# A change to a kernel

A Trainium2 kernel in Tile. Each change is traced through the code before it is run; then its result is given, and at the end why.

## The inputs

From the reference program:

~~~python
D_MODEL = 1024
BATCH = 1
SEQ = 1024
DEPTH = 2
GRID_W = 64
CTX_LEN = 256
HEAD_DIM = 64
N_Q_HEADS = 8
N_KV_HEADS = 2
Q_PER_KV = N_Q_HEADS // N_KV_HEADS
ATTN_WIDTH = N_Q_HEADS * HEAD_DIM
KV_WIDTH = N_KV_HEADS * HEAD_DIM
N_FOURIER_GROUPS = 8
FOURIER_GROUP_DIM = 64
FOURIER_WIDTH = N_FOURIER_GROUPS * FOURIER_GROUP_DIM
MIX_WIDTH = ATTN_WIDTH + FOURIER_WIDTH
IN_WIDTH = ATTN_WIDTH + 2 * KV_WIDTH + FOURIER_WIDTH
WINDOW = 128
BLOCK = 128
FFN_HIDDEN = -(-8 * D_MODEL // (3 * 256)) * 256
ROPE_THETA = 10000.0
ROPE_PAIRS_PER_AXIS = HEAD_DIM // 4
RMS_EPS = 1e-6
N_MOD = 6
NEG_INF = -1e30
kernel_name = 'hybrid_fourier_windowed_gqa_dit_block'
_drawn_inputs = setup_inputs
def setup_inputs(seed: int = 0) -> dict:
    key = jax.random.key(seed)
    ks = jax.random.split(key, 17)
    f32 = jnp.float32
    D = D_MODEL
    def nrm(k, shape, s):
        return jax.random.normal(k, shape, f32) * s
    return {
        'x': nrm(ks[0], (BATCH, SEQ, D), 1.0),
        'c': nrm(ks[1], (BATCH, D), 1.0),
        'ctx': nrm(ks[2], (BATCH, CTX_LEN, D), 1.0),
        'c_ctx': nrm(ks[3], (D,), 1.0),
        'w_ada': nrm(ks[4], (DEPTH, D, N_MOD * D), 0.5 * D ** -0.5),
        'b_ada': nrm(ks[5], (DEPTH, N_MOD * D), 0.02),
        'norm_pre_mix': 1.0 + nrm(ks[6], (DEPTH, D), 0.05),
        'norm_post_mix': 1.0 + nrm(ks[7], (DEPTH, D), 0.05),
        'norm_pre_ffn': 1.0 + nrm(ks[8], (DEPTH, D), 0.05),
        'norm_post_ffn': 1.0 + nrm(ks[9], (DEPTH, D), 0.05),
        'w_in': nrm(ks[10], (DEPTH, D, IN_WIDTH), D ** -0.5),
        'w_out': nrm(ks[11], (DEPTH, MIX_WIDTH, D), MIX_WIDTH ** -0.5),
        'w_fourier': nrm(ks[12], (DEPTH, N_FOURIER_GROUPS, FOURIER_GROUP_DIM, FOURIER_GROUP_DIM), FOURIER_GROUP_DIM ** -0.5),
        'sink': nrm(ks[13], (DEPTH, N_Q_HEADS), 0.5),
        'w_gate': nrm(ks[14], (DEPTH, D, FFN_HIDDEN), D ** -0.5),
        'w_up': nrm(ks[15], (DEPTH, D, FFN_HIDDEN), D ** -0.5),
        'w_down': nrm(ks[16], (DEPTH, FFN_HIDDEN, D), FFN_HIDDEN ** -0.5),
    }
def setup_inputs(seed=0):
    import zlib
    import numpy as np
    out = dict(_drawn_inputs(seed))
    spreads = {}
    factors = {'norm_pre_mix': 2.73, 'norm_post_mix': 2.752, 'norm_post_ffn': 2.807, 'sink': 64.0}
    for name, (base, spread) in spreads.items():
        noise = np.random.default_rng([zlib.crc32(name.encode()), seed]).standard_normal(out[name].shape)
        drawn = base * np.exp(spread * noise) if base else spread * noise
        out[name] = __import__('jax').numpy.asarray(drawn.astype(out[name].dtype))
    for name, factor in factors.items():
        out[name] = (out[name] * factor).astype(out[name].dtype)
    return out
~~~

## The kernel

This version passes the check below. Parts that the changes do not touch are left out, as marked.

~~~python
# ... lines 1 to 3 stand in the diff
import concourse.tile as tile
from concourse import mybir
from concourse.bass_utils import run_bass_kernel_spmd
F32 = mybir.dt.float32
F32R = mybir.dt.float32r
BF16 = mybir.dt.bfloat16
AF = mybir.ActivationFunctionType
ALU = mybir.AluOpType
AX = mybir.AxisListType
L = 2
P = 128
D = 1024
KD = D // P
S = 1024
C = 256
T = C + S
BW = 640
HD = 64
NB = S // P
HID = 2816
KH_ = HID // P
CHUNKS = [(0, 8), (8, 15), (15, 22)]
EPS = 1e-6
NEG = -1e30
ID0, ON0, CC0, SS0, SEL0, ML0, MR0, NCONST = 0, 128, 256, 384, 512, 514, 642, 770
def constants():
# ... lines 30 to 52 left out
    rope = np.zeros((P, 2, S), f32)
    for p in range(P):
        rope[p, 0] = cos[(p % HD) // 2]
        rope[p, 1] = sin[(p % HD) // 2] * (-1.0 if p % 2 == 0 else 1.0)
# ... lines 57 to 69 left out
def layout(inputs):
# ... lines 71 to 77 left out
    b = a["b_ada"].reshape(L, 3, 2, 4, 2, P)
    o["bada"] = b.transpose(5, 0, 1, 3, 4, 2).reshape(P, L, 48)
    g = np.stack([a[n] for n in ("norm_pre_mix", "norm_post_mix", "norm_pre_ffn", "norm_post_ffn")], axis=1)
    o["gain"] = g.reshape(L, 4, KD, P).transpose(3, 0, 1, 2)
    w = a["w_in"].reshape(L, KD, P, 10, P)
    w = w[:, :, :, [4, 5, 0, 1, 2, 3, 6, 7, 8, 9], :]
    o["win"] = w.transpose(0, 3, 2, 1, 4).reshape(L, 10, P, 1024)
    for n, m in (("w_out", KD), ("w_gate", KH_), ("w_up", KH_)):
        o[n.replace("_", "")] = a[n].reshape(L, KD, P, m, P).transpose(0, 3, 2, 1, 4).reshape(L, m, P, 1024)
    o["wdown"] = a["w_down"].reshape(L, KH_, P, KD, P).transpose(0, 3, 2, 1, 4).reshape(L, KD, P, HID)
    w = np.zeros((L, P, 4, P), np.float32)
    f = a["w_fourier"].reshape(L, 4, 2, HD, HD)
    for b in range(2):
        s = slice(HD * b, HD * b + HD)
        w[:, s, :, s] = f[:, :, b].transpose(0, 2, 1, 3)
    o["wfour"] = w
    o["sink"] = np.broadcast_to(a["sink"][None], (P, L, 8))
    return o
def mix(*parts):
    live = [[g, 0, n] for g, n in parts]
    while live:
        p = min(live, key=lambda e: (e[1] + 0.5) / e[2])
        p[1] += 1
        if next(p[0], StopIteration) is StopIteration:
            live.remove(p)
def run(*gens):
# ... lines 104 to 109 stand in the diff
        nc = self.nc
        (one, self.raw, self.hi, self.lo, self.tmp, self.rp, self.qsp, self.sm,
         self.sc, self.ps) = pools
        self.X = one.tile([P, KD, T], F32, name="X")
# ... lines 114 to 127 stand in the diff
        self.ALT = self.A[:, 1024:1536]
        self.cst = one.tile([P, NCONST - 2 * P], F32, name="cst")
        self.bf = one.tile([P, 3 * P], BF16, name="bf")
        self.cT = one.tile([P, KD, 32], F32, name="cT")
        cin = one.tile([P, KD, 2], F32, name="cin")
# ... lines 133 to 140 stand in the diff
        nc.sync.dma_start(cin[:], io["cin"])
        nc.sync.dma_start(self.cst[:], io["const"][:, 0:ML0])
        nc.sync.dma_start(self.gain[:], io["gain"])
        nc.sync.dma_start(self.bada[:], io["bada"])
        nc.sync.dma_start(self.sink[:], io["sink"])
        msk = self.tmp.tile([P, 2 * P], F32, tag="t", name="msk")
# ... lines 147 to 158 stand in the diff
            r.append((a, min(b, C), 1))
# ... lines 160 to 165 stand in the diff
            h = w // 2
            return t[:, 512 - h:512 + h], [(0, h), (h, w)]
        return t[:, 0:w], [(0, w)]
    def weight(self, src, w=1024):
        nc = self.nc
        raw = self.raw.tile([P, 1024], F32, tag="raw", name="raw")
        nc.sync.dma_start(raw[:, 0:w], src)
        hi = self.hi.tile([P, 1024], F32R, tag="hi", name="hi")
        lo = self.lo.tile([P, 1024], F32R, tag="lo", name="lo")
        nc.scalar.copy(hi[:, 0:w], raw[:, 0:w])
        nc.gpsimd.tensor_tensor(lo[:, 0:w], raw[:, 0:w], hi[:, 0:w].bitcast(F32), op=ALU.subtract)
        return hi, lo
    def gemm(self, ps, parts, w, x, n):
        hi, lo = w
        for k in range(n):
            xh, xl = x(k)
            ks = slice(P * k, P * k + P)
            for i, (wt, xt) in enumerate(((hi, xh), (lo, xh), (hi, xl))):
                for a, b in parts:
                    self.nc.tensor.matmul(ps[:, a:b], wt[:, ks], xt[:, a:b],
# ... lines 186 to 201 stand in the diff
            for f in range(4):
                nc.tensor.matmul(p2[:, 2 * f:2 * f + 2], t[:, P * f:P * f + P],
                                 self.cst[:, SEL0:SEL0 + 2], start=True, stop=True)
            a, u4 = u // 4, u % 4
            ks = slice(2 * u4, 2 * u4 + 2)
            m = self.mod[l][:, a, ks]
            bias = self.bada[:, l, 4 * u:4 * u + 4].rearrange("p (k w) -> p k w", k=2)
            nc.vector.tensor_tensor(m, p2[:].rearrange("p (k w j) -> p k w j", k=2, w=2),
                                    bias.unsqueeze(3).broadcast_to([P, 2, 2, 2]), op=ALU.add)
            def gains(n):
                return self.gain[:, l, n, ks].unsqueeze(2).broadcast_to([P, 2, 2])
            s = self.scl[l]
            if a == 0:
                nc.vector.scalar_tensor_tensor(s[:, 0, ks], m[:, :, 1], 1.0, gains(0), op0=ALU.add, op1=ALU.mult)
            elif a == 1:
                nc.vector.tensor_tensor(s[:, 1, ks], m[:, :, 0], gains(1), op=ALU.mult)
            else:
# ... lines 219 to 244 stand in the diff
            for s0, s1, j in self.segs(a, b):
                c = slice(s0 - a, s1 - a)
                sh = self.mod[l][:, sm, k, sw, j:j + 1]
                nc.vector.scalar_tensor_tensor(t[:, c], self.X[:, k, s0:s1], self.scl[l][:, 2 * which, k, j:j + 1],
                                               r[:, c], op0=ALU.mult, op1=ALU.mult)
                hh, hl = self.H[:, 2 * k, c], self.H[:, 2 * k + 1, c]
# ... lines 251 to 310 stand in the diff
            c = slice(s0 - a, s1 - a)
            if j:
                nc.scalar.copy(dst[:, c], ps[:, c])
                continue
            w = s1 - s0
            p = slice(s0 - C, s1 - C)
            sw = self.tmp.tile([P, BW], F32, tag="t", name="sw")
            nc.vector.stream_shuffle(sw[:, 0:w], ps[:, c], [i ^ 1 for i in range(32)])
            nc.vector.tensor_tensor(dst[:, c], ps[:, c], self.COS[:, p], op=ALU.mult)
            nc.gpsimd.tensor_tensor(sw[:, 0:w], sw[:, 0:w], self.SIN[:, p], op=ALU.mult)
            nc.gpsimd.tensor_tensor(dst[:, c], dst[:, c], sw[:, 0:w], op=ALU.add)
    def attn(self, l, ctx, n):
        nc = self.nc
        q0 = P * n if ctx else C + P * n
        if ctx:
            k0, k1 = 0, 0
        else:
            k0, k1 = max(n - 1, 0), min(n + 2, NB)
        w = P * (k1 - k0)
        kts = [2 + k for k in range(k0, k1)] + [0, 1]
        for g in range(2):
            qs = self.qsp.tile([P, 4, P], F32R, tag="qs", name="qs")
            for o in range(2):
# ... lines 334 to 348 stand in the diff
                        loc = s[:, 512 - w:512]
                        ls = slice(C + P * k0, C + P * k1)
                        nc.tensor.matmul(loc, q, self.KHI[g][:, ls], start=True, stop=False)
                        if n > 0:
                            nc.tensor.matmul(loc[:, 0:P], self.bf[:, 0:P], self.bf[:, P:2 * P], start=False, stop=False)
                        if n < NB - 1:
                            nc.tensor.matmul(loc[:, w - P:w], self.bf[:, 0:P], self.bf[:, 2 * P:3 * P],
                                             start=False, stop=False)
                        nc.tensor.matmul(loc, q, self.KLO[g][:, ls], start=False, stop=True)
                    nc.tensor.matmul(s[:, 512:512 + C], q, self.KHI[g][:, 0:C], start=True, stop=False)
# ... lines 359 to 381 stand in the diff
                    tp = self.ps.tile([P, 512], F32, tag="ps", name="tp")
                    for i in ks:
# ... lines 384 to 408 stand in the diff
    def split(self, hi, lo, src):
        self.nc.scalar.copy(hi, src)
        self.nc.vector.tensor_tensor(lo, src, hi.bitcast(F32), op=ALU.subtract)
    def fourier(self, l):
        nc, X, H = self.nc, self.X, self.H
        nc.sync.dma_start(self.ALT, self.io["alt"])
        wf = self.tmp.tile([P, 512], F32, tag="t", name="wf")
        nc.sync.dma_start(wf[:], self.io["wfour"][l].rearrange("p q d -> p (q d)"))
        for i, c0 in ((0, CC0), (1, SS0)):
            ps = self.ps.tile([P, 512], F32, tag="ps", name="abps")
            nc.tensor.matmul(ps[:], self.cst[:, c0:c0 + P], wf[:], start=True, stop=True)
            nc.scalar.copy(self.AB[:, :, P * i:P * i + P], ps[:].rearrange("p (q d) -> p q d", q=4))
        wcol = self.sm.tile([P, 4, 2], F32, tag="wcol", name="wcol")
        yield
        for p in range(4):
            u = X[:, 4 + p, C:T]
            ot = self.tmp.tile([P, 512], F32, tag="t", name="odd")
            nc.gpsimd.memset(ot[:, 0:1], 0.0)
            nc.vector.tensor_tensor(ot[:, 1:512], u[:, 1:512], u[:, 1023:512:-1], op=ALU.subtract)
            nc.vector.tensor_tensor(u[:, 1:512], u[:, 1:512], u[:, 1023:512:-1], op=ALU.add)
            uc = self.sm.tile([P, 2], F32, tag="uc", name="uc")
            nc.vector.tensor_copy(uc[:, 0:1], u[:, 512:513])
            jk = self.tmp.tile([P, 512], F32, tag="t", name="junk")
            nc.vector.tensor_tensor_reduce(out=jk[:], in0=u[:, 0:512], in1=self.ALT, scale=1.0,
                                           scalar=u[:, 512:513], op0=ALU.mult, op1=ALU.add, accum_out=uc[:, 1:2])
            wp = self.ps.tile([P, 2], F32, tag="ps", name="wps")
# ... lines 435 to 437 left out
                ps = self.ps.tile([P, 512], F32, tag="ps", name="v12")
# ... lines 439 to 443 left out
        for half in range(2):
            tabs = [self.weight(self.io["tabs"][2 * e + half]) for e in range(2)]
            for p in range(4):
                ps = self.ps.tile([P, 512], F32, tag="ps", name="pq")
# ... lines 448 to 458 left out
                nc.vector.scalar_tensor_tensor(t[:], self.ALT[:, h0:h0 + 256], wcol[:, p, 0:1], ps[:, 0:256],
                                               op0=ALU.mult, op1=ALU.add)
                nc.vector.tensor_tensor(u[:, h0:h0 + 256], t[:], ps[:, 256:512], op=ALU.subtract)
                z = 1 if half == 0 else 0
                top = S - h0 - z
                nc.vector.tensor_tensor(u[:, top:top - (256 - z):-1], t[:, z:256], ps[:, 256 + z:512], op=ALU.add)
                if half == 0:
                    nc.vector.tensor_copy(u[:, 512:513], wcol[:, p, 1:2])
                yield
        if l > 0:
            return
        th, tl = self.weight(self.io["tabs"][4])
        for p in range(4):
            u = X[:, 4 + p, 0:C]
            ps = self.ps.tile([P, 512], F32, tag="ps", name="vc")
# ... lines 474 to 477 left out
            self.split(vh, vl, ps[:])
            po = self.ps.tile([P, C], F32, tag="ps", name="fc")
            for e in range(2):
                for j in range(2):
                    vs = slice(256 * j + P * e, 256 * j + P * e + P)
                    tsl = slice(512 * e + 256 * j, 512 * e + 256 * j + 256)
                    for z, (a, b) in enumerate(((vh, th), (vh, tl), (vl, th))):
                        nc.tensor.matmul(po[:], a[:, vs], b[:, tsl], start=(e + j + z == 0),
# ... lines 486 to 572 stand in the diff
    arrays = {**layout(inputs), **constants()}
    arrays = {n: np.ascontiguousarray(arrays[n]) for n in INS}
    nc = bacc.Bacc("TRN2", target_bir_lowering=False, num_devices=1)
# ... lines 576 to 582 stand in the diff
    out = np.asarray(r.results[0]["out"])
# ... lines 584 to 601 stand in the diff
~~~

## The check

Each version is built for the chip and then run in the instruction-level simulator with its race detector on. The run must end, and the outputs must be finite and agree with the reference within bounds. A version can fail by a data race, a semaphore race, a deadlock, NaN or inf, wrong values, a read of memory that it has not written, or a refusal by the build. The simulator fills memory that was never written with NaN and refuses most reads of bytes that still belong to an earlier tile. Tile gives a tile its slot at its first write; tiles of one tag take their slots in the order in which the code first writes them, while other ready work may be reordered; a deadlock over slots is found when the kernel is built.

## Change 1, to the kernel above

~~~diff
--- before.py
+++ after.py
@@ -1,3 +1,4 @@
+from itertools import chain
 import numpy as np
 import concourse.bacc as bacc
 import concourse.bass as bass
@@ -104,6 +105,14 @@
     for g in gens:
         for _ in g:
             pass
+def steps(gen, n):
+    for _ in range(n):
+        next(gen, None)
+def part(gen, n):
+    for _ in range(n):
+        if next(gen, StopIteration) is StopIteration:
+            return
+        yield
 class Net:
     def __init__(self, tc, pools, io):
         self.tc, self.nc, self.io = tc, tc.nc, io
@@ -114,14 +123,15 @@
         self.H = one.tile([P, 16, BW], F32R, name="H")
         self.G = one.tile([P, 16 * BW], F32R, name="G")
         self.A = one.tile([P, 8 * BW], F32, name="A")
-        self.PTX = one.tile([P, 3 * 512], F32R, name="PTX")
+        self.PTX = one.tile([P, 512], F32R, name="PTX")
         g = self.G
         self.KHI = [g[:, T * i:T * i + T] for i in range(2)]
         self.KLO = [g[:, 2 * T + T * i:2 * T + T * i + T] for i in range(2)]
         self.V = g[:, 4 * T:6 * T].rearrange("p (t g d) -> p t g d", g=2, d=P)
         self.PT = [g[:, 6 * T + 512 * i:6 * T + 512 * i + 512] for i in range(5)]
-        self.PT += [self.PTX[:, 512 * i:512 * i + 512] for i in range(3)]
+        self.PT.append(self.PTX[:])
         self.npt = self.npp = 0
+        self.rs = {}
         self.PP = [self.A[:, 2560 + BW * i:2560 + BW * i + BW] for i in range(4)]
         self.COS, self.SIN = self.A[:, 0:S], self.A[:, S:2 * S]
         self.AB = self.A[:, 0:1024].rearrange("p (q c) -> p q c", q=4)
@@ -133,8 +143,7 @@
         self.bada = one.tile([P, L, 48], F32, name="bada")
         self.gain = one.tile([P, L, 4, KD], F32, name="gain")
         self.sink = one.tile([P, L, 8], F32, name="sink")
-        self.sink8 = one.tile([P, L, 8], F32, name="sink8")
-        self.eps = one.tile([P, 1], F32, name="eps")
+        self.mhalf = one.tile([P, 8], F32, name="mhalf")
         self.mod = [one.tile([P, 3, KD, 2, 2], F32, name=f"mod{l}") for l in range(L)]
         self.scl = [one.tile([P, 4, KD, 2], F32, name=f"scl{l}") for l in range(L)]
         self.xs = tc.dram_tile([P, KD, T], F32, name="xs")
@@ -147,12 +156,12 @@
         nc.sync.dma_start(msk[:], io["const"][:, ML0:NCONST])
         self.ident = self.cst[:, ID0:ID0 + P]
         self.ones = self.cst[:, ON0:ON0 + P]
-        nc.vector.memset(self.eps[:], EPS)
+        nc.vector.memset(self.mhalf[:], -0.5)
         nc.gpsimd.memset(self.cT[:], 0.0)
         nc.scalar.activation(self.cT[:, :, 0:2], cin[:], AF.Silu)
         nc.vector.tensor_copy(self.bf[:, 0:P], self.ident)
         nc.vector.tensor_copy(self.bf[:, P:3 * P], msk[:])
-        nc.vector.tensor_scalar(self.sink8[:], self.sink[:], 8.0, None, op0=ALU.mult)
+        nc.vector.tensor_scalar(self.sink[:], self.sink[:], -1.0, None, op0=ALU.mult)
     def segs(self, a, b):
         r = []
         if a < C:
@@ -160,6 +169,14 @@
         if b > C:
             r.append((max(a, C), b, 0))
         return r
+    def regions(self, w, narrow):
+        if not narrow:
+            yield 0, w, *self.psum(w)
+            return
+        h = w // 2 if w > 512 else w
+        for a in range(0, w, h):
+            t = self.ps.tile([P, 512], F32, tag="ps", name="accn")
+            yield a, a + h, t[:, 0:h], [(0, h)]
     def psum(self, w):
         t = self.sc.tile([P, 1024], F32, tag="sc", name="acc")
         if w > 512:
@@ -186,16 +203,28 @@
                                           start=(k == 0 and i == 0), stop=(k == n - 1 and i == 2))
     def ada(self, l, units):
         nc = self.nc
+        todo = [(u, q) for u in units for q in range(4)]
+        raws = []
+        def load():
+            if todo:
+                u, q = todo.pop(0)
+                raw = self.raw.tile([P, 2, 512], F32, tag="raw", name="wada")
+                nc.sync.dma_start(raw[:], self.io["wada"][l, u, q].rearrange("p (k n) -> p k n", k=2))
+                raws.append(raw)
+        load()
+        yield
         for u in units:
             ps = self.ps.tile([P, 512], F32, tag="ps", name="ada")
             for q in range(4):
-                raw = self.raw.tile([P, 2, 512], F32, tag="raw", name="wada")
-                nc.sync.dma_start(raw[:], self.io["wada"][l, u, q].rearrange("p (k n) -> p k n", k=2))
+                load()
+                raw = raws.pop(0)
                 for r in range(2):
                     k = 2 * q + r
                     g = 32 * (k % 4)
                     nc.tensor.matmul(ps[g:g + 32, :], self.cT[:, k, :], raw[:, r, :],
                                      start=(k < 4), stop=(k >= 4))
+                if q < 3:
+                    yield
             t = self.tmp.tile([P, 512], F32, tag="t", name="adat")
             nc.scalar.copy(t[:], ps[:])
             p2 = self.ps.tile([P, 8], F32, tag="ps", name="ada2")
@@ -219,26 +248,50 @@
                 nc.vector.scalar_tensor_tensor(s[:, 2, ks], m[:, :, 0], 1.0, gains(2), op0=ALU.add, op1=ALU.mult)
                 nc.vector.tensor_tensor(s[:, 3, ks], m[:, :, 1], gains(3), op=ALU.mult)
             yield
-    def rstd(self, src, w, eng):
+    def stats(self, src, w, eng, key):
         nc = self.nc
         s = self.rp.tile([P, BW], F32, tag="r", name="ssq")
         for k in range(KD):
             if k == 0:
                 nc.scalar.activation(s[:, 0:w], src(k), AF.Square)
-                continue
-            t = self.tmp.tile([P, BW], F32, tag="t", name="sq")
-            nc.scalar.activation(t[:, 0:w], src(k), AF.Square)
-            eng.tensor_tensor(s[:, 0:w], s[:, 0:w], t[:, 0:w], op=ALU.add)
-        ps, parts = self.psum(w)
-        for a, b in parts:
-            nc.tensor.matmul(ps[:, a:b], self.ones, s[:, a:b], start=True, stop=True)
-        r = self.rp.tile([P, BW], F32, tag="r", name="r")
-        nc.scalar.activation(r[:, 0:w], ps, AF.Sqrt, bias=self.eps[:], scale=1.0 / D)
-        nc.vector.reciprocal(r[:, 0:w], r[:, 0:w])
-        return r
-    def prenorm(self, l, which, a, b, eng):
-        nc = self.nc
-        r = self.rstd(lambda k: self.X[:, k, a:b], b - a, eng)
+            else:
+                t = self.tmp.tile([P, BW], F32, tag="t", name="sq")
+                nc.scalar.activation(t[:, 0:w], src(k), AF.Square)
+                eng.tensor_tensor(s[:, 0:w], s[:, 0:w], t[:, 0:w], op=ALU.add)
+            if k % 2:
+                yield
+        n = w // P
+        ps = self.ps.tile([P, 8], F32, tag="ps", name="nps")
+        for t in range(n):
+            nc.tensor.matmul(ps[:, t:t + 1], s[:, P * t:P * t + P], self.ones[:, 0:1], start=True, stop=True)
+        m = self.sm.tile([P, 8], F32, tag="nm", name="nm")
+        r = self.sm.tile([P, 8], F32, tag="nr", name="nr")
+        e = self.sm.tile([P, 8], F32, tag="ne", name="ne")
+        m, r, e = m[:, 0:n], r[:, 0:n], e[:, 0:n]
+        nc.vector.tensor_scalar(m, ps[:, 0:n], 1.0 / D, EPS, op0=ALU.mult, op1=ALU.add)
+        nc.gpsimd.tensor_tensor(r, m, self.mhalf[:, 0:n], op=ALU.pow)
+        nc.vector.tensor_tensor(e, r, r, op=ALU.mult)
+        nc.vector.tensor_tensor(e, e, m, op=ALU.mult)
+        nc.vector.tensor_scalar(e, e, -0.5, 1.5, op0=ALU.mult, op1=ALU.add)
+        nc.vector.tensor_tensor(r, r, e, op=ALU.mult)
+        self.rs[key] = r
+        yield
+    def spread(self, key, w):
+        nc = self.nc
+        r = self.rs.pop(key)
+        ps = self.sc.tile([P, 1024], F32, tag="sc", name="rps")
+        for t in range(w // P):
+            nc.tensor.matmul(ps[:, P * t:P * t + P], r[:, t:t + 1].broadcast_to([P, P]), self.ident,
+                             start=True, stop=True)
+        rr = self.rp.tile([P, BW], F32, tag="r", name="r")
+        nc.scalar.copy(rr[:, 0:w], ps[:, 0:w])
+        return rr
+    def xstats(self, a, b, eng, key):
+        return self.stats(lambda k: self.X[:, k, a:b], b - a, eng, key)
+    def prenorm(self, l, which, a, b, key):
+        nc = self.nc
+        r = self.spread(key, b - a)
+        yield
         sm, sw = ((0, 0), (1, 1))[which]
         for k in range(KD):
             t = self.tmp.tile([P, BW], F32, tag="t", name="hn")
@@ -251,60 +304,68 @@
                 nc.scalar.activation(hh, t[:, c], AF.Identity, bias=sh)
                 nc.vector.scalar_tensor_tensor(hl, t[:, c], sh, hh.bitcast(F32), op0=ALU.add, op1=ALU.subtract)
             yield
+    def acc(self, a, b):
+        return lambda k: self.A[:, BW * k:BW * k + b - a]
     def postnorm(self, l, which, a, b, eng, done=None):
         nc = self.nc
         w = b - a
-        acc = lambda k: self.A[:, BW * k:BW * k + w]
-        r = self.rstd(acc, w, eng)
+        acc, x = self.acc(a, b), lambda k: self.X[:, k, a:b]
+        mixed, res = (x, acc) if which == 0 else (acc, x)
+        yield from self.stats(mixed, w, eng, "post")
+        r = self.spread("post", w)
         for k in range(KD):
             t = self.tmp.tile([P, BW], F32, tag="t", name="pn")
             for s0, s1, j in self.segs(a, b):
                 c = slice(s0 - a, s1 - a)
-                nc.vector.scalar_tensor_tensor(t[:, c], acc(k)[:, c], self.scl[l][:, 1 + 2 * which, k, j:j + 1],
+                nc.vector.scalar_tensor_tensor(t[:, c], mixed(k)[:, c], self.scl[l][:, 1 + 2 * which, k, j:j + 1],
                                                r[:, c], op0=ALU.mult, op1=ALU.mult)
-            eng.tensor_tensor(self.X[:, k, a:b], self.X[:, k, a:b], t[:, 0:w], op=ALU.add)
+            eng.tensor_tensor(x(k), res(k), t[:, 0:w], op=ALU.add)
             if done:
                 done(k)
             yield
     def hx(self, c0):
         return lambda k: (self.H[:, 2 * k, c0:], self.H[:, 2 * k + 1, c0:])
-    def inproj(self, l, blk):
+    def inproj(self, l, blk, narrow=False):
         nc = self.nc
         b0, b1 = BW * blk, BW * blk + BW
-        for mt in range(10):
+        for mt in ((6, 7, 8, 9, 1, 0, 2, 3, 4, 5), range(10))[blk]:
             a = C if (l == 1 and blk == 0 and mt >= 2) else b0
             w = b1 - a
             wt = self.weight(self.io["win"][l, mt])
-            ps, parts = self.psum(w)
-            self.gemm(ps, parts, wt, self.hx(a - b0), KD)
-            if mt == 0:
-                kr = self.tmp.tile([P, BW], F32, tag="t", name="kr")
-                self.rope(kr[:], ps, a, b1)
-                for g in range(2):
-                    sl = slice(HD * g, HD * g + HD)
-                    hi, lo = self.KHI[g], self.KLO[g]
-                    for h in (g, 1 - g):
-                        nc.scalar.copy(hi[HD * h:HD * h + HD, a:b1], kr[sl, :])
-                    for h in (g, 1 - g):
-                        nc.vector.tensor_tensor(lo[HD * h:HD * h + HD, a:b1], kr[sl, :],
-                                                hi[sl, a:b1].bitcast(F32), op=ALU.subtract)
-            elif mt == 1:
-                vt = self.tmp.tile([P, BW], F32, tag="t", name="vt")
-                nc.scalar.copy(vt[:], ps)
-                for i0, i1 in ((0, 3), (3, 5)):
-                    n = i1 - i0
-                    p2 = self.ps.tile([P, 512], F32, tag="ps", name="vps")
-                    for i in range(i0, i1):
-                        nc.tensor.transpose(p2[:, P * (i - i0):P * (i - i0) + P], vt[:, P * i:P * i + P], self.ident)
-                    src = p2[:, 0:P * n].rearrange("p (t g d) -> p t g d", g=2, d=HD)
-                    v = self.V[:, b0 // P + i0:b0 // P + i1]
-                    nc.scalar.copy(v[:, :, :, 0:HD], src)
-                    nc.vector.tensor_tensor(v[:, :, :, HD:P], src, v[:, :, :, 0:HD].bitcast(F32), op=ALU.subtract)
-            elif mt < 6:
-                self.rope(self.X[:, mt - 2, a:b1], ps, a, b1)
-            else:
-                nc.scalar.copy(self.X[:, mt - 2, a:b1], ps)
-            yield
+            for r0, r1, ps, parts in self.regions(w, narrow and mt >= 2):
+                self.gemm(ps, parts, wt, self.hx(a - b0 + r0), KD)
+                self.evac(mt, ps, a + r0, a + r1)
+            yield
+    def evac(self, mt, ps, a, b):
+        nc = self.nc
+        w = b - a
+        if mt == 0:
+            kr = self.tmp.tile([P, BW], F32, tag="t", name="kr")
+            self.rope(kr, ps, a, b)
+            for g in range(2):
+                sl = slice(HD * g, HD * g + HD)
+                hi, lo = self.KHI[g], self.KLO[g]
+                for h in (g, 1 - g):
+                    nc.scalar.copy(hi[HD * h:HD * h + HD, a:b], kr[sl, 0:w])
+                for h in (g, 1 - g):
+                    nc.vector.tensor_tensor(lo[HD * h:HD * h + HD, a:b], kr[sl, 0:w],
+                                            hi[sl, a:b].bitcast(F32), op=ALU.subtract)
+        elif mt == 1:
+            vt = self.tmp.tile([P, BW], F32, tag="t", name="vt")
+            nc.scalar.copy(vt[:, 0:w], ps)
+            for i0 in range(0, w // P, 4):
+                n = min(4, w // P - i0)
+                p2 = self.ps.tile([P, 512], F32, tag="ps", name="vps")
+                for i in range(n):
+                    nc.tensor.transpose(p2[:, P * i:P * i + P], vt[:, P * (i0 + i):P * (i0 + i) + P], self.ident)
+                src = p2[:, 0:P * n].rearrange("p (t g d) -> p t g d", g=2, d=HD)
+                v = self.V[:, a // P + i0:a // P + i0 + n]
+                nc.scalar.copy(v[:, :, :, 0:HD], src)
+                nc.vector.tensor_tensor(v[:, :, :, HD:P], src, v[:, :, :, 0:HD].bitcast(F32), op=ALU.subtract)
+        elif mt < 6:
+            self.rope(self.X[:, mt - 2, a:b], ps, a, b)
+        else:
+            nc.scalar.copy(self.X[:, mt - 2, a:b], ps)
     def rope(self, dst, ps, a, b):
         nc = self.nc
         for s0, s1, j in self.segs(a, b):
@@ -334,15 +395,14 @@
                 a, b = slice(HD * o, HD * o + HD), slice(HD - HD * o, P - HD * o)
                 src = self.X[a, 2 * g:2 * g + 2, q0:q0 + P]
                 nc.scalar.copy(qs[a, o::2, :], src)
-                nc.vector.tensor_tensor(qs[b, o::2, :], src, qs[a, o::2, :].bitcast(F32), op=ALU.subtract)
+                nc.gpsimd.tensor_tensor(qs[b, o::2, :], src, qs[a, o::2, :].bitcast(F32), op=ALU.subtract)
             mx = self.sm.tile([P, 4], F32, tag="mx", name="mx")
             ng = self.sm.tile([P, 4], F32, tag="ng", name="ng")
             sm = self.sm.tile([P, 4], F32, tag="su", name="su")
-            pv = self.ps.tile([P, 512], F32, tag="ps", name="pv")
             for u in range(2):
+                us = slice(2 * u, 2 * u + 2)
                 pp = []
                 for h in (2 * u, 2 * u + 1):
-                    hd = 4 * g + h
                     s = self.sc.tile([P, 1024], F32, tag="sc", name="score")
                     q = qs[:, h, :]
                     if w:
@@ -359,23 +419,25 @@
                     nc.tensor.matmul(s[:, 512:512 + C], q, self.KLO[g][:, 0:C], start=False, stop=True)
                     sv = s[:, 512 - w:512 + C]
                     hs = slice(h, h + 1)
-                    nc.vector.tensor_reduce(mx[:, hs], sv, axis=AX.X, op=ALU.max)
-                    nc.vector.tensor_scalar(ng[:, hs], mx[:, hs], self.sink8[:, l, hd:hd + 1], -0.125,
-                                            op0=ALU.max, op1=ALU.mult)
                     p = self.PP[self.npp % len(self.PP)]
                     self.npp += 1
                     pp.append(p)
-                    nc.scalar.activation(p[:, 0:w + C], sv, AF.Exp, bias=ng[:, hs], scale=0.125,
-                                         accum_out=sm[:, hs])
-                us = slice(2 * u, 2 * u + 2)
+                    with self.tc.high_priority(offset=0):
+                        nc.vector.tensor_reduce(mx[:, hs], sv, axis=AX.X, op=ALU.max)
+                        nc.vector.scalar_tensor_tensor(ng[:, hs], mx[:, hs], -0.125, self.sink[:, l, 4 * g + h:4 * g + h + 1],
+                                                       op0=ALU.mult, op1=ALU.min)
+                        nc.scalar.activation(p[:, 0:w + C], sv, AF.Exp, bias=ng[:, hs], scale=0.125,
+                                             accum_out=sm[:, hs])
+                sk = self.sink[:, l, 4 * g + 2 * u:4 * g + 2 * u + 2]
                 se = self.sm.tile([P, 2], F32, tag="se", name="se")
-                nc.vector.tensor_tensor(se[:], ng[:, us], self.sink[:, l, 4 * g + 2 * u:4 * g + 2 * u + 2], op=ALU.add)
+                nc.vector.tensor_tensor(se[:], ng[:, us], sk, op=ALU.subtract)
                 nc.scalar.activation(se[:], se[:], AF.Exp)
                 nc.vector.tensor_tensor(se[:], se[:], sm[:, us], op=ALU.add)
                 nc.vector.reciprocal(se[:], se[:])
                 for h in range(2):
                     p = pp[h][:, 0:w + C]
                     nc.gpsimd.tensor_tensor(p, p, se[:, h:h + 1].broadcast_to([P, w + C]), op=ALU.mult)
+                pv = self.ps.tile([P, 256], F32, tag="ps", name="pv")
                 for i0 in range(0, len(kts), 2):
                     ks = range(i0, min(i0 + 2, len(kts)))
                     m = 256 * len(ks)
@@ -384,25 +446,23 @@
                         for h in range(2):
                             o = 256 * (i - i0) + P * h
                             nc.tensor.transpose(tp[:, o:o + P], pp[h][:, P * i:P * i + P], self.ident)
-                    ph, pl = (self.PT[(self.npt + e) % 8] for e in range(2))
+                    ph, pl = (self.PT[(self.npt + e) % 6] for e in range(2))
                     self.npt += 2
                     nc.scalar.copy(ph[:, 0:m], tp[:, 0:m])
                     nc.vector.tensor_tensor(pl[:, 0:m], tp[:, 0:m], ph[:, 0:m].bitcast(F32), op=ALU.subtract)
                     for i in ks:
                         o = 256 * (i - i0)
                         for e, pt in enumerate((ph, pl)):
-                            nc.tensor.matmul(pv[:, 256 * u:256 * u + 256], self.V[:, kts[i], g, :], pt[:, o:o + 256],
+                            nc.tensor.matmul(pv[:], self.V[:, kts[i], g, :], pt[:, o:o + 256],
                                              start=(i == 0 and e == 0), stop=(i == len(kts) - 1 and e == 1))
-                if u == 0:
-                    yield
-            t = self.tmp.tile([P, 512], F32, tag="t", name="pvl")
-            nc.scalar.copy(t[0:HD, :], pv[HD:P, :])
-            for o in range(2):
-                dst = self.X[HD * o:HD * o + HD, 2 * g:2 * g + 2, q0:q0 + P]
-                v = pv[0:HD, :].rearrange("p (m o q) -> p m o q", o=2, q=P)[:, :, o]
-                e = t[0:HD, :].rearrange("p (m o q) -> p m o q", o=2, q=P)[:, :, o]
-                nc.vector.tensor_tensor(dst, v, e, op=ALU.add)
-            yield
+                t = self.tmp.tile([P, 256], F32, tag="t", name="pvl")
+                for o in range(2):
+                    c, os = slice(P * o, P * o + P), slice(HD * o, HD * o + HD)
+                    nc.scalar.copy(t[os, c], pv[HD:P, c])
+                    dst = self.X[os, 2 * g + u, q0:q0 + P]
+                    nc.scalar.copy(dst, pv[0:HD, c])
+                    nc.gpsimd.tensor_tensor(dst, dst, t[os, c], op=ALU.add)
+                yield
     def attns(self, l, blocks):
         for ctx, n in blocks:
             yield from self.attn(l, ctx, n)
@@ -486,87 +546,122 @@
                                          stop=(e == 1 and j == 1 and z == 2))
             nc.scalar.copy(u, po[:])
             yield
-    def outproj(self, l, a, b):
+    def outproj(self, l, a, b, narrow=False):
         nc = self.nc
         w = b - a
         for k in range(KD):
             self.split(self.H[:, 2 * k, 0:w], self.H[:, 2 * k + 1, 0:w], self.X[:, k, a:b])
-        src = self.io["xin"] if l == 0 else self.xs
-        for k in range(KD):
-            nc.sync.dma_start(self.X[:, k, a:b], src[:, k, a:b])
         yield
         for m in range(KD):
             wt = self.weight(self.io["wout"][l, m])
+            for r0, r1, ps, parts in self.regions(w, narrow):
+                self.gemm(ps, parts, wt, self.hx(r0), KD)
+                nc.scalar.copy(self.X[:, m, a + r0:a + r1], ps)
+            yield
+    def residual(self, l, a, b):
+        src = self.io["xin"] if l == 0 else self.xs
+        for k in range(KD):
+            self.nc.sync.dma_start(self.acc(a, b)(k), src[:, k, a:b])
+    def hid(self, w):
+        return lambda i: (self.G[:, BW * 2 * i:BW * 2 * i + w], self.G[:, BW * (2 * i + 1):BW * (2 * i + 1) + w])
+    def ffn_up(self, l, a, b, ci):
+        nc = self.nc
+        w = b - a
+        f0, f1 = CHUNKS[ci]
+        for f in range(f0, f1):
+            wt = self.weight(self.io["wgate"][l, f])
             ps, parts = self.psum(w)
             self.gemm(ps, parts, wt, self.hx(0), KD)
-            nc.scalar.copy(self.A[:, BW * m:BW * m + w], ps)
-            yield
-    def ffn(self, l, a, b, n0=0, n1=3):
+            t = self.tmp.tile([P, BW], F32, tag="t", name="gate")
+            nc.scalar.activation(t[:, 0:w], ps, AF.Silu)
+            yield
+            wt = self.weight(self.io["wup"][l, f])
+            ps, parts = self.psum(w)
+            self.gemm(ps, parts, wt, self.hx(0), KD)
+            nc.vector.tensor_tensor(t[:, 0:w], t[:, 0:w], ps, op=ALU.mult)
+            hh, hl = self.hid(w)(f - f0)
+            self.split(hh, hl, t[:, 0:w])
+            yield
+    def ffn_down(self, l, a, b, ci):
         nc = self.nc
         w = b - a
-        hid = lambda i: (self.G[:, BW * 2 * i:BW * 2 * i + w], self.G[:, BW * (2 * i + 1):BW * (2 * i + 1) + w])
-        for ci in range(n0, n1):
-            f0, f1 = CHUNKS[ci]
-            for f in range(f0, f1):
-                wt = self.weight(self.io["wgate"][l, f])
-                ps, parts = self.psum(w)
-                self.gemm(ps, parts, wt, self.hx(0), KD)
-                t = self.tmp.tile([P, BW], F32, tag="t", name="gate")
-                nc.scalar.activation(t[:, 0:w], ps, AF.Silu)
-                wt = self.weight(self.io["wup"][l, f])
-                ps, parts = self.psum(w)
-                self.gemm(ps, parts, wt, self.hx(0), KD)
-                nc.vector.tensor_tensor(t[:, 0:w], t[:, 0:w], ps, op=ALU.mult)
-                hh, hl = hid(f - f0)
-                self.split(hh, hl, t[:, 0:w])
-                yield
-            n = f1 - f0
-            for m in range(KD):
-                wt = self.weight(self.io["wdown"][l, m, :, P * f0:P * f1], P * n)
-                ps, parts = self.psum(w)
-                self.gemm(ps, parts, wt, hid, n)
-                acc = self.A[:, BW * m:BW * m + w]
-                if ci == 0:
-                    nc.scalar.copy(acc, ps)
+        f0, f1 = CHUNKS[ci]
+        n = f1 - f0
+        for m in range(KD):
+            wt = self.weight(self.io["wdown"][l, m, :, P * f0:P * f1], P * n)
+            ps, parts = self.psum(w)
+            self.gemm(ps, parts, wt, self.hid(w), n)
+            acc = self.acc(a, b)(m)
+            if ci == 0:
+                nc.scalar.copy(acc, ps)
+            else:
+                nc.vector.tensor_tensor(acc, acc, ps, op=ALU.add)
+            yield
+    def program(self):
+        nc = self.nc
+        A, B = (0, BW), (BW, T)
+        for k in range(KD):
+            nc.sync.dma_start(self.X[:, k, 0:BW], self.io["xin"][:, k, 0:BW])
+        ada = self.ada(0, range(12))
+        run(self.xstats(*A, nc.vector, "A"))
+        pre = self.prenorm(0, 0, *A, "A")
+        next(ada), next(pre)
+        for u in range(4):
+            steps(ada, 4)
+            steps(pre, 2)
+        for k in range(KD):
+            nc.sync.dma_start(self.X[:, k, BW:T], self.io["xin"][:, k, BW:T])
+        work = chain(ada)
+        first, side = iter(()), self.xstats(*B, nc.gpsimd, "B")
+        for l in range(L):
+            last = l == L - 1
+            ap = self.inproj(l, 0)
+            mix((part(ap, 4), 4), (first, 13), (part(work, 5), 5))
+            nc.sync.dma_start(self.COS, self.io["rope"][:, 0])
+            nc.sync.dma_start(self.SIN, self.io["rope"][:, 1])
+            mix((ap, 6), (side, 5), (part(work, 8), 8))
+            bp = self.inproj(l, 1, True)
+            run(self.prenorm(l, 0, *B, "B"), part(bp, 2))
+            self.PP = self.PP[0:4]
+            first = ([(True, 0), (True, 1)] if l == 0 else []) + [(False, 0), (False, 1)]
+            mix((bp, 8), (self.attns(l, first), 4 * len(first)), (part(work, 8), 8))
+            self.PP = self.PP[0:4] + [self.A[:, 1920:2560]]
+            blocks = [A, B] if l == 0 else [(C, C + 512), (C + 512, T)]
+            rest = [(False, n) for n in range(2, NB)]
+            run(self.attns(l, rest))
+            mix((self.fourier(l), 18 if l == 0 else 14), (work, 20))
+            run(self.outproj(l, *blocks[0], True))
+            self.residual(l, *blocks[0])
+            side = chain(self.postnorm(l, 0, *blocks[0], nc.vector), self.xstats(*blocks[0], nc.vector, "A"))
+            mix((self.outproj(l, *blocks[1]), 9), (side, 18))
+            self.residual(l, *blocks[1])
+            side = chain(self.postnorm(l, 0, *blocks[1], nc.vector), self.xstats(*blocks[1], nc.vector, "B"))
+            if not last:
+                work = self.ada(l + 1, range(12))
+            run(self.prenorm(l, 1, *blocks[0], "A"))
+            for i, b in enumerate(blocks):
+                def done(k, b=b, last=last):
+                    if last:
+                        nc.sync.dma_start(self.io["out"][:, k, b[0] - C:b[1] - C], self.X[:, k, b[0]:b[1]])
+                    else:
+                        nc.sync.dma_start(self.xs[:, k, b[0]:b[1]], self.X[:, k, b[0]:b[1]])
+                mix((self.ffn_up(l, *b, 0), 16), (side, 18), (part(work, 7), 7))
+                mix((self.ffn_down(l, *b, 0), 8), (part(work, 3), 3))
+                mix((self.ffn_up(l, *b, 1), 14), (part(work, 6), 6))
+                mix((self.ffn_down(l, *b, 1), 8), (part(work, 3), 3))
+                if i == 0:
+                    mix((self.ffn_up(l, *b, 2), 14), (part(work, 6), 6))
+                    side = self.prenorm(l, 1, *blocks[1], "B")
                 else:
-                    nc.vector.tensor_tensor(acc, acc, ps, op=ALU.add)
-                yield
-    def layer(self, l):
-        nc = self.nc
-        A, B = (0, BW), (BW, T)
-        nc.sync.dma_start(self.COS, self.io["rope"][:, 0])
-        nc.sync.dma_start(self.SIN, self.io["rope"][:, 1])
-        run(self.prenorm(l, 0, *A, nc.vector if l == 0 else nc.gpsimd), self.inproj(l, 0))
-        self.PP = self.PP[0:4]
-        run(self.prenorm(l, 0, *B, nc.gpsimd))
-        bp = self.inproj(l, 1)
-        next(bp), next(bp)
-        first = ([(True, 0), (True, 1)] if l == 0 else []) + [(False, 0), (False, 1)]
-        mix((bp, 9), (self.attns(l, first), 4 * len(first)))
-        self.PP = self.PP[0:4] + [self.A[:, 1920:2560]]
-        rest = [(False, n) for n in range(2, NB)]
-        parts = [(self.attns(l, rest), 4 * len(rest)), (self.fourier(l), 18 if l == 0 else 14)]
-        if l == 0:
-            parts.append((self.ada(0, range(4, 12)), 9))
-        mix(*parts)
-        if l == 0:
-            blocks = [A, B]
-        else:
-            blocks = [(C, C + 512), (C + 512, T)]
-        for b in blocks:
-            run(self.outproj(l, *b), self.postnorm(l, 0, *b, nc.gpsimd))
-        for i, b in enumerate(blocks):
-            def done(k, b=b):
-                if l == 0:
-                    nc.sync.dma_start(self.xs[:, k, b[0]:b[1]], self.X[:, k, b[0]:b[1]])
-                else:
-                    nc.sync.dma_start(self.io["out"][:, k, b[0] - C:b[1] - C], self.X[:, k, b[0]:b[1]])
-            run(self.prenorm(l, 1, *b, nc.gpsimd))
-            if l == 0:
-                mix((self.ffn(l, *b), 46), (self.ada(1, range(6 * i, 6 * i + 6)), 7))
+                    side = iter(()) if last else self.xstats(*A, nc.vector, "A")
+                    mix((self.ffn_up(l, *b, 2), 14), (side, 6), (work, 6))
+                    side = iter(()) if last else self.prenorm(l + 1, 0, *A, "A")
+                mix((self.ffn_down(l, *b, 2), 8), (side, 9), (part(work, 3), 3))
+                side = self.postnorm(l, 1, *b, nc.vector, done)
+            if last:
+                run(side)
             else:
-                run(self.ffn(l, *b))
-            run(self.postnorm(l, 1, *b, nc.gpsimd if i == 0 or l == 0 else nc.vector, done))
+                first, side = side, self.xstats(*B, nc.vector, "B")
 INS = ["xin", "cin", "wada", "bada", "gain", "win", "wout", "wgate", "wup", "wdown", "wfour", "sink",
        "const", "rope", "tabs", "alt"]
 def kernel(**inputs):
@@ -576,7 +671,7 @@
     io = {n: nc.dram_tensor("in_" + n, a.shape, mybir.dt.from_np(a.dtype), kind="ExternalInput").ap()
           for n, a in arrays.items()}
     io["out"] = nc.dram_tensor("out", (P, KD, S), F32, kind="ExternalOutput").ap()
-    with tile.TileContext(nc) as tc:
+    with tile.TileContext(nc, schedule_with_timeline_sim=True) as tc:
         build(tc, io)
     nc.finalize()
     r = run_bass_kernel_spmd(nc, [{"in_" + n: a for n, a in arrays.items()}], core_ids=[0])
@@ -584,18 +679,10 @@
     return np.ascontiguousarray(out.transpose(2, 1, 0).reshape(1, S, D))
 def build(tc, io):
     psum = bass.MemoryType.PSUM
-    with (tc.tile_pool(name="one", bufs=1) as one, tc.tile_pool(name="raw", bufs=3) as raw,
+    with (tc.tile_pool(name="one", bufs=1) as one, tc.tile_pool(name="raw", bufs=4) as raw,
           tc.tile_pool(name="hi", bufs=3) as hi, tc.tile_pool(name="lo", bufs=3) as lo,
           tc.tile_pool(name="tmp", bufs=3) as tmp, tc.tile_pool(name="rp", bufs=2) as rp,
           tc.tile_pool(name="qsp", bufs=3) as qsp, tc.tile_pool(name="sm", bufs=4) as sm,
           tc.tile_pool(name="sc", bufs=2, space=psum) as sc, tc.tile_pool(name="ps", bufs=4, space=psum) as ps):
         net = Net(tc, (one, raw, hi, lo, tmp, rp, qsp, sm, sc, ps), io)
-        X = net.X
-        nc = tc.nc
-        for k in range(KD):
-            nc.sync.dma_start(X[:, k, 0:BW], io["xin"][:, k, 0:BW])
-        run(net.ada(0, range(4)))
-        for k in range(KD):
-            nc.sync.dma_start(X[:, k, BW:T], io["xin"][:, k, BW:T])
-        for l in range(L):
-            net.layer(l)
+        net.program()
~~~

### Trace

1. Hunks in order.
- Import `chain`; helpers `steps`, `part`.
- `PTX` shrinks to 512 columns; `PT` has 5+1 = 6 entries; `self.rs` added.
- `sink8` and `eps` removed, `mhalf` [P,8] added; `sink` negated in place.
- `regions`: narrow accumulators from tag "ps".
- `ada`: prefetch on tag "raw", more yields.
- `rstd` becomes `stats` (tags "r", "t", "ps", "nm", "nr", "ne", GpSimd `pow`) and `spread` (tags "sc", "r").
- `postnorm` swaps X and A roles for `which == 0`.
- `inproj`/`evac`: new tile order for block 0.
- `attn`: q low part moved to GpSimd; min with the negated sink; `pv` [P,256] per `u`; `% 6`; new evacuation.
- `outproj` writes X; `residual` loads A; FFN split in two; `program` reschedules everything.
- `schedule_with_timeline_sim=True`; raw `bufs` 3 to 4.

2. SBUF space. PTX frees 2·512·4 = 4096 B; raw gains one slot of 4096 B. New sm tags are 3 × 4 slots × 32 B = 384 B, and `mhalf` replaces two small tiles. Net growth is a few hundred bytes; the full total cannot be formed from the printed lines. PSUM stays 2×2 + 4 = 8 banks.

3. Moved q subtract. `nc.gpsimd.tensor_tensor(qs[b, o::2, :], src, qs[a, o::2, :].bitcast(F32), ...)`. For o=0 both inputs start at partition 0 and the output at 64; for o=1 the inputs are at 64 and the output at 0. Both inputs share a start partition and all operands are SBUF. Can GpSimd write partitions other than those it read? The Trainium skill, "GPSIMD Engine Reference", states that for `tensor_tensor` each core works on its own 16 partitions, which speaks against an output shifted by 64. Whether the builder refuses this form, the Trainium skill does not say. The float32r output on GpSimd has the form of `lo` in `weight`. The partition shift stays open as a build risk.

4. `op=ALU.pow` on GpSimd: operands `m`, `mhalf`, `r` are SBUF, start at partition 0, and `mhalf` is written by `memset` in the constructor. On opcode legality the Trainium skill does not say. The Newton step r·(1.5 − 0.5·m·r²) is correct.

5. `stats`/`spread` arithmetic. `matmul(ps[:, t:t+1], s[:, P*t:P*t+P], ones[:, 0:1])` gives per-token sums on partitions; each matmul is a single start/stop group, so clearing bits leaves earlier columns' data. w=640 gives n=5, w=512 gives n=4, both ≤ 8. In `spread`, out[m,n] = Σ_k r[k,t]·ident[k,n] = r[n,t], as wanted. Each 128-column output lies in one bank (t=4 at column 512). The stride-0 stationary operand is new; its legality is not stated.

6. Sink. With s' = −sink, min(−0.125·mx, s') = −0.125·max(mx, 8·sink), the old value. `ng − sk` = ng + sink. The signs agree.

7. Attention evacuation. Old destination: rows HD·o, plane 2g+m, from column block (m, o), with m = u. New: `X[os, 2*g+u]` from columns `P*o` of the per-u `pv`. The mapping is the same. `dst` and `t[os, c]` both start at HD·o. The first overwrite (u=0) comes after `qs` has copied both planes 2g and 2g+1. `% 6` matches six PT entries. "ps" holds `pv`, `tp` and at most one open `ada` tile: 3 of 4.

8. `ada` progress in layer 0. Yields total 1 + 12·4 = 49. `next(ada)` plus 4×4 steps take 17 (units 0–3), and each `steps(pre, 2)` for k=2u, 2u+1 follows unit u. `part(work, n)` advances n: 5+8+8 = 21, total 38. `(work, 20)` runs to exhaustion beside `fourier`, so units 4–11 are written before `postnorm` reads `scl[:,1]`. For layer 1: 7+3+6+3+6+3 = 28 in i=0, then 7+3+6+3 = 19 gives 47, and `(work, 6)` finishes the rest before `prenorm(l + 1, 0, ...)`.

9. Is X block B overwritten before its statistics? Layer 0: the first mix runs block 0's mt 6–9, writing columns 0:640 only; `xstats(*B)` reads 640:1280. `prenorm B` precedes `bp`. Block A's X has been consumed by `pre` (8 k steps done). No clash.

10. Layer 1 entry, buffer A. `first` is `postnorm(0, 1, B)`, reading `acc` in A over 5+8 = 13 yields. `mix` exhausts it before the COS/SIN loads overwrite A[0:2048], and mt 6–9 need no rope. `xstats B` runs after it. In H, `prenorm(1,0,A)` writes beside `ffn_down(B, 2)`, which reads G and not H. KHI/V in G are written in the second mix, after the last `ffn_down`.

11. `attns(first)` beside `bp`: blocks n=0,1 need keys up to C+384 = 640 and `part(bp, 2)` has already written K and V of block 1. q columns 256:512 are in block A. `rest` runs after `bp` ends. PP[4] = A[1920:2560] overlaps SIN only after the last rope. In layer 1, blk 0, mt≥2: a=256, w=384, not narrow; `hx(256)` covers 384 columns. Narrow w=640 gives two regions of 320, with `parts` (0,320) within `hx(r0)`.

12. Output projection. `outproj` splits X into H before writing X. `residual(blocks[0])` fills A after `fourier` has ended; `postnorm` gives x = res + t. `residual(blocks[1])` is issued after the mix exhausts the first `side`. The second `side` runs beside `ffn_up(b0, 0)`, done before `ffn_down` overwrites A. For i=1 `side` is `postnorm(l,1,b0)`, likewise ended before `ffn_down(b1, 0)`. `prenorm(l,1,b1)` overwrites H only after `ffn_up(b0, 2)`. `xstats(*A)` follows block A's final update. Key "B" is stored before each pop.

13. Slots, tag "t" (3). The `gate` tile is now live across a yield until the `wup` gemm. Side tiles `sq`, `pn` and `adat` are written and read with no yield between, and they depend on nothing issued later. In step with write order, at most one side step (2 `sq`) passes while `gate` holds one slot; the other two turn over freely.

14. Tag "r" (2): `ssq` dies at its matmuls, `r` lives through one norm. After outproj, postnorm's `r`, then `ssq`, then prenorm's `r` each follow a freed slot. Tag "nr" (4): layer 0's "B" result is popped before further stats; in the FFN, "B" is held across no other stats call until `prenorm(l,1,b1)`. Tag "raw" (4): across a yield `ada` holds one prefetched tile whose reader is issued later; weight raws are freed by `hi`/`lo`, which wait only on earlier gemms. Tag "ps": the open `ada` tile across yields leaves three; narrow gemm tiles close within their step, as do `pv`/`tp`. Fourier lines 435–458 are left out.

15. Weighing. Data flow, indices and slot lifetimes close on the printed lines. What stays open is legality at build: the GpSimd subtract with shifted output, GpSimd `pow`, and the broadcast stationary operand, then SBUF space and a scheduler deadlock. None is shown certain. The riskiest data access is A's reuse by COS/SIN over the pending post-FFN accumulator, closed by `mix((part(ap, 4), 4), (first, 13), ...)` exhausting `first` before the rope loads. The forecast is a pass, with a build refusal as the chief alternative.

Verdict before the run: it passes the check (chance of passing: 57 in 100).

### Result

The version passed the check.

## Why change 1 passed

A near version deadlocked:

~~~text
DeadlockException: Deadlock detected!
Tile tp_1872 (needed by I-1873, InstMatmult from kernel.py::436) is waiting for a slot of tag 'ps' of pool 'ps' (bufs=2); all of that tag's slots are held by ada_1787, pv_1835.
Tile qs_2597 (needed by I-2598, InstTensorCopy from kernel.py::386) is waiting for a slot of tag 'qs' (without tag= or offset=, a tile's tag is its name) of pool 'qsp' (bufs=3); all of that tag's slots are held by qs_1999, qs_2171, qs_2371.
Tile score_2129 (needed by I-2130, InstMatmult from kernel.py::401) is waiting for a slot of tag 'sc' of pool 'sc' (bufs=3); all of that tag's slots are held by score_2008, score_2017, score_2120.
[cut]
~~~

From that version to this one (the hunks that bear on the fault; 13 others are left out):

~~~diff
--- before.py
+++ after.py
@@ -672,5 +684,5 @@
           tc.tile_pool(name="tmp", bufs=3) as tmp, tc.tile_pool(name="rp", bufs=2) as rp,
           tc.tile_pool(name="qsp", bufs=3) as qsp, tc.tile_pool(name="sm", bufs=4) as sm,
-          tc.tile_pool(name="sc", bufs=3, space=psum) as sc, tc.tile_pool(name="ps", bufs=2, space=psum) as ps):
+          tc.tile_pool(name="sc", bufs=2, space=psum) as sc, tc.tile_pool(name="ps", bufs=4, space=psum) as ps):
         net = Net(tc, (one, raw, hi, lo, tmp, rp, qsp, sm, sc, ps), io)
         net.program()
~~~

The tightest place is tag "ps". The `ada` accumulator `self.ps.tile([P, 512], F32, tag="ps", name="ada")` now stays open across `if q < 3: yield`, and `part(work, 8)` runs in the same `mix` as `self.attns(l, first)`. Attention needs `pv` and `tp` together: `pv` is written from the first key pair on and is freed only after the last pair, whose `tp` must get a slot meanwhile. That makes three live tiles.

The rule comes from the code and the message: a slot returns only after its tile's last access, which for `ada` and `pv` is their last reader. The near version had `name="ps", bufs=2`: `tp_1872` waits while `ada_1787` and `pv_1835` hold both slots. `pv` cannot finish without that `tp`, and `ada` is freed only by `nc.scalar.copy(t[:], ps[:])` into `adat`, a tile of tag "t" that the code writes after `pvl`, whose first write reads the finished `pv`. The `qs` and `score` waits likely follow from this stall. The build gave no program.

This version keeps `tc.tile_pool(name="ps", bufs=4, space=psum)`, so three tiles fit in four slots; `accn` tiles close within their step. `sc` at `bufs=2` holds PSUM to 2×2 + 4 = 8 banks. The place of the `pv` line does not set when the slot is given, since that comes at the first write; but `pv` is now one tile per `u`, read out before the `yield`, so it no longer stays open across a step. `bufs=3` is not run.

The trace in hindsight. Steps 7 and 14 decided it: "`pv`, `tp` and at most one open `ada` tile: 3 of 4" is the count that the near version's `bufs=2` broke.

Step 3 is false in "speaks against an output shifted by 64": the Q7 cores are counted from each operand's start partition, so the shift is no objection.

The pass settles, for the build and the simulator only, the shifted GpSimd subtract, `ALU.pow` on GpSimd, the broadcast stationary operand in `spread`, SBUF space and slot deadlock. Their behaviour on a chip is not run.

Step 2 could not form the SBUF total; step 14 rested partly on left-out Fourier lines.

To carry over. When a change interleaves generators and leaves a PSUM accumulator open across a `yield`, count for each pool tag the tiles that must be live together, the open one plus those the interleaved step needs at once, and compare the count with `bufs`.
